# A change to a kernel

A Trainium2 kernel in raw Bass for eight cores. Each change is traced through the code before it is run; then its result is given, and at the end why.

## The inputs

From the reference program:

~~~python
D_MODEL = 2048
BATCH = 1
SEQ = 8192
DEPTH = 1
DEC_BATCH = 4
DEC_SEQ = 2048
HEAD_DIM = 128
N_HEADS_A = 8
N_KV_A = 2
N_HEADS_B = 8
D_A = N_HEADS_A * HEAD_DIM
D_KV_A = N_KV_A * HEAD_DIM
D_B = N_HEADS_B * HEAD_DIM
D_MIX = D_A + D_B
D_IN = D_A + 2 * D_KV_A + D_A + 4 * D_B
N_META = 16
GRID_W = 64
WIN_R_MAX = 8
WIN_C = 16
Q_BLOCK = 128
ROPE_THETA = 10000.0
EPS = 1e-6
def setup_inputs(seed: int = 0) -> dict:
    key = jax.random.key(seed)
    ks = jax.random.split(key, 12)
    f32 = jnp.float32
    return {
        "x_prompt": jax.random.normal(ks[0], (BATCH, SEQ, D_MODEL), f32),
        "x_sample": jax.random.normal(ks[1], (DEC_BATCH, DEC_SEQ, D_MODEL), f32),
        "meta_tokens": jax.random.normal(ks[2], (N_META, D_MODEL), f32),
        "norm_w": 1.0 + 0.02 * jax.random.normal(ks[3], (DEPTH, D_MODEL), f32),
        "w_in": jax.random.normal(ks[4], (DEPTH, D_MODEL, D_IN), f32) * D_MODEL ** -0.5,
        "q_norm_a": 1.0 + 0.02 * jax.random.normal(ks[5], (DEPTH, HEAD_DIM), f32),
        "k_norm_a": 1.0 + 0.02 * jax.random.normal(ks[6], (DEPTH, HEAD_DIM), f32),
        "q_norm_b": 1.0 + 0.02 * jax.random.normal(ks[7], (DEPTH, HEAD_DIM), f32),
        "k_norm_b": 1.0 + 0.02 * jax.random.normal(ks[8], (DEPTH, HEAD_DIM), f32),
        "rpb": 0.1 * jax.random.normal(ks[9], (DEPTH, N_HEADS_B, 2 * WIN_R_MAX - 1, 2 * WIN_C - 1), f32),
        "w_out": jax.random.normal(ks[10], (DEPTH, D_MIX, D_MODEL), f32) * D_MIX ** -0.5,
    }
~~~

## The kernel

This version passes the check below. Parts that the changes do not touch are left out, as marked.

~~~python
import contextlib
import numpy as np
import concourse.bass as bass
import concourse.mybir as mybir
from concourse.bass_utils import run_bass_kernel_spmd
F32 = mybir.dt.float32
BF16 = mybir.dt.bfloat16
ACT = mybir.ActivationFunctionType
ALU = mybir.AluOpType
AX = mybir.AxisListType
D = 2048
HD = 128
NEG = -30000.0
EPS = 1e-6
NCORES = 8
META = 12
G_QA, G_ZA, G_QB, G_KB, G_VB, G_ZB, G_OUT = 0, 6, 10, 14, 18, 22, 26
C_KV = 1024
SEQS = (
    {"tag": "p", "slots": 12, "own": 2, "nk": 64, "cls": (0, 1, 2, 2, 2, 2, 3, 4), "ncls": 5,
     "kts": [list(range(b, b + 5)) for b in range(8)]},
    {"tag": "s", "slots": 10, "own": 0, "nk": 16, "cls": (0, 1, 2, 2, 2, 2, 2, 2), "ncls": 3,
# ... lines 23 to 25 left out
    def __init__(self):
        self.steps, self.cnt, self.n = [], {}, {}
    def num(self, name):
        self.n[name] = self.n.get(name, 0) + 1
        return self.n[name] - 1
    def get(self, name):
        return self.cnt.get(name, 0)
    def add(self, kind, it, **incs):
        s = dict(it)
        s["kind"], s["at"] = kind, dict(self.cnt)
        for name, by in incs.items():
            self.cnt[name] = self.cnt.get(name, 0) + by
        self.steps.append(s)
def pipe(items, stages):
    n = len(items)
    for t in range(n + max(d for d, _ in stages)):
        for d, fn in stages:
            if 0 <= t - d < n:
                fn(items[t - d])
        yield
def vpos(seq, c):
    return (c + 51) % 64 if c < seq["nk"] else 64
def make_plan():
    P = Plan()
    groups = []
    for _ in SEQS:
        for hp in range(4):
# ... lines 53 to 56 left out
    def cast(g):
        P.add("cast", {"g": g}, dcast=16)
        cast_at[g] = P.get("dcast")
    hold = [True]
    def issue():
        if len(loaded) < len(groups):
            i = len(loaded) % (4 if len(loaded) < 4 else 2)
            g = groups[len(loaded)]
            P.add("wl", {"g": g, "slot": i, "cast": cast_at.get(g)}, **{f"dw{i}": 16})
            loaded.append((i, P.get(f"dw{i}")))
    used = [0]
    def next_w(g):
        while not hold[0] and len(loaded) < used[0] + 2 and len(loaded) < len(groups):
            issue()
        assert groups[used[0]] == g
        used[0] += 1
        return loaded[used[0] - 1]
# ... lines 74 to 76 left out
    def load(it):
        if it.get("src"):
            it["x"] = P.num("x")
            P.add("load", {**it, "bias_free": free["pr"][0]}, **{f"dxf{it['x'] % 2}": 16})
    def sq(it):
        if it.get("src"):
            P.add("sq", {**it, "pv_free": r_free[0]["pv"] if "vt" in it else P.get("pv")}, xst=3)
    def sc(it):
        if it.get("src"):
            P.add("sc", it, xb=1)
    def tr(it):
        if it.get("src"):
            it["pair"] = P.num("pair") % 2
            P.add("tr", it, xtr=1)
            it["xtr"] = P.get("xtr")
    def trev_a(it):
        if it.get("src"):
            P.add("trev", {**it, "chunks": (0, 8)})
            it["chunks"] = (8, 16)
    def trev(it):
        if it.get("src"):
            P.add("trev", {**it, "pfree": it.get("pfree", P.get("proj"))}, **{f"pr{it['pair']}": 1})
            xT[it["slot"]] = (f"pr{it['pair']}", P.get(f"pr{it['pair']}"))
    def pj(it):
        if it.get("first"):
            it["grp"]["w"] = next_w(it["grp"]["g"])
        it["pu"] = P.num("u") % 2
        P.add("pj", {**it, "w": it["grp"]["w"], "xT": xT.get(it.get("slot"))}, proj=1)
        it["proj"] = P.get("proj")
    def ev(it):
        pu = it["pu"]
        if it["what"] == "qk":
            it["k"] = P.num("k")
        if it["what"] == "z":
            P.add("zev", it, **{f"ev{pu}": 1})
        else:
            P.add("ev", it, **{f"ev{pu}": 1})
        it["ev"] = (f"ev{pu}", P.get(f"ev{pu}"))
    def rope(it):
        if it.get("rope"):
            it["r"] = P.num("rope") % 4
            it["bex_free"] = r_free[0]["bex"]
            P.add("rope", it, **{f"drope{it['r']}": 16})
            it["rope_at"] = P.get(f"drope{it['r']}")
    def kst(it):
        if it["what"] == "qk":
            P.add("kst", it, qst=4, qp={0: 1, 1: 4}.get(it["g"], 0))
            it["qst"], it["qp"] = P.get("qst"), P.get("qp")
    def qtok(it):
        if it["what"] == "qk":
            P.add("qtok", it, qr=1 if it["g"] == 0 else 0, qt=1)
    def qtr(it):
        if it["what"] == "qk":
            P.add("qtr", it, ttr=1)
            it["ttr"] = P.get("ttr")
    def qcp(it):
        if it["what"] == "qk":
            P.add("qcp", it, tcp=1)
    def kv(it):
        it["pu"] = P.num("u") % 2
        it["k"] = P.num("k")
        it["r_free"] = dict(r_free[0] if it["t"] < 13 else P.cnt)
        for name in ("sc", "pv", "xtr", "asc"):
            it["r_free"][name] = it["r_free"].get(name, 0)
        P.add("kv", {**it, "xT": xT[it["slot"]]}, proj=1)
        it["proj"] = P.get("proj")
    def vev(it):
        P.add("vev", it, vev=1)
        it["vev"] = P.get("vev")
    def kev(it):
        P.add("kev", it, **{f"ev{it['pu']}": 1})
        it["ev"] = (f"ev{it['pu']}", P.get(f"ev{it['pu']}"))
    marks = {"out": 0, "aproj": 0}
    r_free = [{}]
    free = {"sc": [0, 0], "pv": [0, 0], "zt": [0, 0], "pr": [(0, 0), (0, 0)]}
    def bproj(seq, hp, by_tile=False):
        P.add("ones_b", {"hp": hp, "pv_at": P.get("pv")})
        own, n = seq["own"], seq["slots"]
        items = []
        for name, g, slots in (("KBT", G_KB, list(range(n)) + [META]), ("VBE", G_VB, list(range(n)) + [META]),
                               ("QTB", G_QB, range(own, own + 8)), ("ZGB", G_ZB, range(own, own + 8))):
            grp = {"g": g + hp}
            for i, slot in enumerate(slots):
                items.append({"dst": name, "slot": slot, "grp": grp, "first": i == 0, "hp": hp, "j": i if name[0] in "QZ" else slot,
                              "what": {"K": "qk", "Q": "qk", "V": "v", "Z": "z"}[name[0]], "g": {"K": 3, "Q": 2}.get(name[0], 0) if name[0] in "KQ" else None,
                              "sc_free": free["sc"][hp % 2], "pv_free": free["pv"][hp % 2], "zt_free": free["zt"][hp % 2]})
        if by_tile:
            n = seq["slots"] + 1
            items = [it for pair in zip(items[:n], items[n:2 * n]) for it in pair] + items[2 * n:]
            yield from pipe(items, [(6, qtr), (0, pj), (4, qtok), (1, ev), (1, kst), (6, qcp)])
            return
        yield from pipe(items, [(3, qtr), (0, pj), (1, ev), (1, kst), (2, qtok), (3, qcp)])
    def bias(seq, hp):
        P.add("bias", {"hp": hp, "tag": seq["tag"], "ncls": seq["ncls"], "pr": free["pr"][hp % 2], "out": marks["out"]}, **{f"dbias{hp % 2}": 16})
    def battn(seq, hp, gen, inside, after):
        items = [{"b": b, "hl": hl, "hp": hp, "cls": seq["cls"][b], "kts": [META] + seq["kts"][b], "q": b} for b in range(8) for hl in range(2)]
        ready = {"dbias": P.get(f"dbias{hp % 2}"), "tcp": P.get("tcp"), "z": (P.get("ev0"), P.get("ev1"))}
        pv0 = P.get("pv")
        for n, it in enumerate(items):
            it.update(ready)
            it["pv_free"] = pv0 + max(0, n - 2)
        def bs(it):
            it["pair"] = P.num("pair") % 2
            it["i"] = P.num("b")
            P.add("bs", it, sc=1)
            it["sc"] = P.get("sc")
        def badd(it):
            P.add("badd", it, **{f"pr{it['pair']}": 1})
            it["add"] = (f"pr{it['pair']}", P.get(f"pr{it['pair']}"))
        def bexp(it):
            P.add("bexp", it, bex=1)
            it["bex"] = P.get("bex")
        def bpv(it):
            P.add("bpv", it, pv=1)
            it["pv"] = P.get("pv")
        def bfin(it):
            P.add("bfin", it, rl=1, og=1)
        done = 0
        for n, _ in enumerate(pipe(items, [(0, bs), (0, badd), (0, bexp), (1, bpv), (1, bfin)])):
            want = min(inside, (n + 1) * inside // 16)
            for _ in range(want - done):
                next(gen, None)
            done = want
        for _ in range(after):
            next(gen, None)
        free["sc"][hp % 2], free["pv"][hp % 2] = P.get("sc"), P.get("pv")
        free["pr"][hp % 2] = (P.get("pr0"), P.get("pr1"))
        P.add("zt", {"hp": hp, "pfree": marks["out"]}, **{f"dzt{hp % 2}": 16})
        free["zt"][hp % 2] = P.get(f"dzt{hp % 2}")
    def kvphase(seq):
        nk = seq["nk"]
        items = []
        for t in range(nk + 1):
            it = {"t": t, "np": 128 if t < nk else 16, "what": "qk", "g": 1, "dst": "KAT", "tag": seq["tag"], "rope": (seq["tag"], t), "vt": vpos(seq, t)}
            if t == nk and seq["tag"] == "p":
                it.update(src=("p", META), slot=10 + t % 2, plain=True)
            elif t == nk:
                it["slot"] = META
            elif seq["tag"] == "p":
                it.update(src=("xall", t), slot=10 + t % 2, plain=True)
            elif t < 10:
                it["slot"] = t
            else:
                it.update(src=("rest", t - 10), slot=8 + t % 2)
            items.append(it)
        yield from pipe(items, [(0, load), (3, tr), (5, vev), (3, trev), (5, kev), (2, rope), (5, kst), (2, sc), (1, sq), (6, qtok),
                                (7, qtr), (7, qcp), (4, kv)])
    def aproj(seq):
        P.add("qrope", {"tag": seq["tag"]}, gq=1)
        items = []
        for what, g in (("qk", G_QA), ("z", G_ZA)):
            for hp in range(4):
                grp = {"g": g + hp}
                for j in range(8):
                    items.append({"dst": "QTA" if what == "qk" else "ZGA", "slot": seq["own"] + j, "j": j, "grp": grp, "first": j == 0, "hp": hp,
                                  "what": what, "g": 0, "tag": seq["tag"], "rope": False})
        yield from pipe(items, [(4, qtr), (0, pj), (1, ev), (3, qtok), (1, kst), (4, qcp)])
    def aattn(seq):
        nk = seq["nk"]
        begin = {"begin": {name: P.get(name) for name in ("tcp", "og", "ev0", "pr0", "pr1")}}
        units = []
        for h in range(8):
            for qc in range(2):
                for u in range(nk // 3 + 1):
                    units.append({"h": h, "qc": qc, "u": u, "cs": list(range(3 * u, min(3 * u + 3, nk + 1))), "nk": nk, "end": u == nk // 3, **begin})
        def score(it):
            it["i"] = P.num("a")
            it["tri"] = P.num("tri") % 2
            P.add("as", it, asc=1)
            it["asc"] = P.get("asc")
            P.add("aexp", it, **{f"tx{it['tri']}": 1})
            it["exp"] = (f"tx{it['tri']}", P.get(f"tx{it['tri']}"))
        def apv(it):
            P.add("apv", it, pv=1)
            if it["end"]:
                P.add("aoev", {**it, "pv": P.get("pv"), "e": P.num("oe") % 2}, oev=1, rl=1, og=1)
                i = P.num("ot") % 4
                P.add("ot", {**it, "og": P.get("og"), "i": i}, **{f"dot{i}": 16})
        todo = [g for g in groups[26:34] + groups[34:50] + groups[50:58] if g not in cast_at] if seq["tag"] == "p" else []
        for n, _ in enumerate(pipe(units, [(0, score), (2, apv)])):
            if todo and n % 11 == 1:
                cast(todo.pop(0))
    def outproj(seq):
        ot = [(name, P.get(name)) for name in ("dot0", "dot1", "dot2", "dot3", "dzt0", "dzt1")]
        items = []
        for n in range(8):
            grp = {"g": G_OUT + n}
            for j in range(8):
                items.append({"what": "out", "grp": grp, "first": j == 0, "j": j, "n": n, "tag": seq["tag"], "own": seq["own"], "ot": ot})
        def xres(it):
            it["y"] = P.num("y") % 4
            P.add("xres", it, **{f"dxr{it['y']}": 16})
            it["xres"] = P.get(f"dxr{it['y']}")
        def yst(it):
            P.add("yst", it, **{f"dout{it['y']}": 16})
        yield from pipe(items, [(4, ev), (4, yst), (0, xres), (3, pj)])
    def norms(seq, ticks=1):
        slots = list(range(seq["slots"])) + ([META] if seq["tag"] == "p" else [])
        items = [{"src": (seq["tag"], s), "slot": s, "pfree": marks["aproj"]} for s in slots]
        if ticks == 1:
            yield from pipe(items, [(0, load), (3, tr), (3, trev), (2, sc), (1, sq)])
        else:
            spread = [it if n == 0 else {} for it in items for n in range(ticks)]
            yield from pipe(spread, [(8, tr), (8, trev_a), (9, trev), (6, sc), (4, sq), (0, load)])
    for seq in SEQS:
        p = seq["tag"] == "p"
        gen = bproj(seq, 0, p)
        if p:
            for i, _ in enumerate(norms(seq)):
                if i == 6:
                    P.add("rpb", {}, dcr=16)
                if i == 8:
                    issue()
                    issue()
                    hold[0] = False
                if i >= 4:
                    next(gen)
                    next(gen)
        bias(seq, 0)
        for _ in gen:
# ... lines 297 to 301 left out
        for hp in range(3):
# ... lines 303 to 310 left out
        r_free[0] = dict(P.cnt)
        gen = kvphase(seq)
        battn(seq, 3, gen, 17, 0)
        for _ in gen:
            pass
        for _ in aproj(seq):
            pass
        marks["aproj"] = P.get("proj")
        aattn(seq)
# ... lines 320 to 324 left out
        for _ in outproj(seq):
            next(gen, None)
        for _ in gen:
# ... lines 328 to 330 left out
def build_program():
    P = make_plan()
    nc = bass.Bass("TRN2", target_bir_lowering=False)
    es = contextlib.ExitStack()
    def dram(name, shape, kind="ExternalInput", dt=F32):
        return nc.dram_tensor(name, list(shape), dt, kind=kind).ap()
# ... lines 337 to 344 left out
    wbf = nc.dram_tensor("wbf", [G_OUT + 8, 128, 16 * 256], BF16).ap()
# ... lines 346 to 350 left out
    with es:
        base = (nc.sbuf_base + 63) // 64 * 64
        cursor = [base]
        def place(name, shape, dt, offset=None):
            size = int(np.prod(shape[1:])) * (4 if dt == F32 else 2)
            if offset is None:
                offset = cursor[0]
                cursor[0] += (size + 31) // 32 * 32
            return nc.alloc_sbuf_tensor_at(name, list(shape), dt, offset=offset)
        def area(size):
            cursor[0] += (size + 31) // 32 * 32
            return cursor[0] - (size + 31) // 32 * 32
        identb = place("identb", [128, 128], BF16)
# ... lines 364 to 372 left out
        qt = [place(f"qt{i}", [128, 256], BF16) for i in range(2)]
# ... lines 374 to 376 left out
        QR = {"p": place("QRp", [128, 8, 2, 128], F32, o_xt), "s": place("QRs", [128, 8, 2, 128], F32, o_xt + 10 * 4096)}
        OTB = place("OTB", [128, 8, 1024], BF16)
        o_og = area(16384)
        OGA = place("OGA", [128, 8, 1024], BF16, o_og)
# ... lines 381 to 384 left out
        xb = [place(f"xb{i}", [128, D], BF16, o_x + 16384 + 4096 * i) for i in range(2)]
        QTA = place("QTA", [128, 8, 1024], BF16, o_x)
        PT = [place(f"PT{i}", [128, 1536], BF16, o_x + 16384 + 3072 * i) for i in range(3)]
        PTB = [place(f"PTB{i}", [128, 768], BF16, o_x + 16384 + 1536 * i) for i in range(3)]
        o_r = area(66656)
        KAT = place("KAT", [128, 2, 8208], BF16, o_r)
        VAE = place("VAE", [128, 65, 2, 130], BF16, o_r + 32832)
        KBT = [place(f"KBT{i}", [128, 2, 13 * 128], BF16, o_r + 21760 * i) for i in range(2)]
        VBE = [place(f"VBE{i}", [128, 13, 2, 130], BF16, o_r + 21760 * i + 6656) for i in range(2)]
        QTB = [place(f"QTB{i}", [128, 2, 1024], BF16, o_r + 21760 * i + 13440) for i in range(2)]
        ZGB = [place(f"ZGB{i}", [128, 2, 1024], BF16, o_r + 21760 * i + 17536) for i in range(2)]
        BIAS = [place("BIAS0", [128, 5, 2, 768], BF16, o_x), place("BIAS1", [128, 5, 2, 768], BF16, o_r + 43520)]
        OTA = place("OTA", [128, 8, 1024], BF16, o_x)
        xfs = [place(f"xfs{i}", [128, D], F32, o_r + 21760 + 8192 * i) for i in range(2)]
# ... lines 399 to 407 left out
        SB = [place(f"SB{i}", [128, 768], F32, o_g + 3072 * i) for i in range(2)]
        SB3 = [place(f"SB3_{i}", [128, 768], F32, o_r + 3584 + 3072 * i) for i in range(2)]
        PTB3 = [place(f"PTB3_{i}", [128, 768], BF16, o_r + 9728 + 1536 * i) for i in range(3)]
        OE = [place(f"OE{i}", [128, 2, 2, 129], F32, o_g + 2112 * i) for i in range(2)]
# ... lines 412 to 414 left out
        psA = es.enter_context(nc.psum_tensor("psA", [128, 6, 512], F32))
        psB = es.enter_context(nc.psum_tensor("psB", [128, 2, 512], F32))
        names = ["dcast", "dcr", "sh", "wsc", "dqr", "gq", "dc", "dcp", "ini", "iniA", "dwk", "xst", "xb", "xtr", "pr0", "pr1", "tx0", "tx1", "proj", "ev0", "ev1", "vev", "qst", "qp", "qr",
                 "qt", "ttr", "tcp", "sc", "bex", "pv", "rl", "og", "asc", "oev"]
        names += [f"{n}{i}" for n in ("dxf", "dbias", "dzt") for i in range(2)] + [f"{n}{i}" for n in ("drope", "dxr", "dout", "dw", "dot") for i in range(4)]
        sem = {n: es.enter_context(nc.semaphore(n)) for n in names}
        class Engine:
            def __init__(self, e):
                self.e, self.passed = e, {}
            def wait_ge(self, name, value):
                if value > self.passed.get(name, 0):
                    self.passed[name] = value
                    self.e.wait_ge(sem[name], value)
        def proj_bank(pu):
            return psA[:, 5, :] if pu == 0 else psB[:, 0, :]
        def pair_bf(p):
            return psA[:, 2 * p:2 * p + 2, :].bitcast(BF16).rearrange("p a n -> p (a n)")
        def pair_f(p):
            return psA[:, 2 * p:2 * p + 2, :].rearrange("p a n -> p (a n)")
        psT = psB[:, 1, :].bitcast(BF16)
        psOB = psA[:, 4, 0:129]
        def pso(j):
            return psB[:, j // 2, (j % 2) * 256:(j % 2) * 256 + 129]
        def heads(t):
            return t.rearrange("p (h d) -> p h d", h=2)
        def rows(s):
            name, t = s["src"]
            src = {"xall": xall, "rest": xrest, "p": xloc["p"], "s": xloc["s"]}[name]
            return src[t * 128:(t + 1) * 128, :]
        def row_bufs(s):
            return (xfs, xbs) if s["src"][0] == "s" else (xf, xb)
        def qk_dst(s):
            if s["dst"] == "KAT":
                return KAT[:, :, s["t"] * 128:s["t"] * 128 + s["np"]]
            j = s["j"]
            if s["dst"] == "QTA":
                return QTA[:, 2 * s["hp"]:2 * s["hp"] + 2, j * 128:(j + 1) * 128]
            return (KBT if s["dst"] == "KBT" else QTB)[s["hp"] % 2][:, :, j * 128:(j + 1) * 128]
        def sync_program():
# ... lines 454 to 456 left out
            for s in P.steps:
                at = lambda n: s["at"].get(n, 0)
                kind = s["kind"]
                if kind == "load":
                    i = s["x"] % 2
                    sp.wait_ge("xb", s["x"] - 1)
                    sp.wait_ge("asc", at("asc"))
                    sp.wait_ge("pr0", s["bias_free"][0])
                    sp.wait_ge("pr1", s["bias_free"][1])
                    if s["src"][0] == "s":
                        sp.wait_ge("pv", at("pv"))
                    SP.dma_start(out=row_bufs(s)[0][i][:], in_=rows(s)).then_inc(sem[f"dxf{i}"], 16)
                elif kind == "zt":
                    hp = s["hp"]
                    sp.wait_ge("og", at("og"))
                    sp.wait_ge("proj", s["pfree"])
                    SP.dma_start_transpose(out=OTB[:, 2 * hp:2 * hp + 2, :].rearrange("p h (b t) -> p (h b) t", b=8),
                                           in_=ZGB[hp % 2][:].rearrange("p h n -> p (h n)")).then_inc(sem[f"dzt{hp % 2}"], 16)
                elif kind == "ot":
                    sp.wait_ge("og", s["og"])
                    SP.dma_start_transpose(out=OTA[:, s["h"], s["qc"] * 512:(s["qc"] + 1) * 512].rearrange("p (j t) -> p j t", j=4),
                                           in_=OGA[:, s["h"], s["qc"] * 512:(s["qc"] + 1) * 512]).then_inc(sem[f"dot{s['i']}"], 16)
                elif kind == "rpb":
                    SP.dma_start(out=rpbt[:], in_=rpbf[0:1, :].partition_broadcast(128)).then_inc(sem["dcr"], 16)
                elif kind == "qrld":
                    sp.wait_ge("proj", s["row_free"])
                    SP.dma_start(out=QR[s["tag"]][:], in_=ropes[s["tag"] + "q"][0:8, :, :, :].rearrange("j p a d -> p j a d")).then_inc(sem["dqr"], 16)
                elif kind == "rope":
# ... lines 485 to 500 left out
        def pool_program():
            po, POOL = Engine(nc.gpsimd), nc.gpsimd
            POOL.dma_start(out=identb[:], in_=identd[:, :]).then_inc(sem["dcp"], 16)
            for s in P.steps:
                at = lambda n: s["at"].get(n, 0)
                kind = s["kind"]
                if kind == "wl":
                    po.wait_ge("proj", at("proj"))
                    src = w_grp
                    if s["cast"]:
                        po.wait_ge("dcast", s["cast"])
                        src = wbf
                    POOL.dma_start(out=ws[s["slot"]][:].rearrange("p c n -> p (c n)"), in_=src[s["g"], :, :]).then_inc(sem[f"dw{s['slot']}"], 16)
                elif kind == "cast":
                    po.wait_ge("asc", at("asc"))
                    POOL.dma_start(out=wbf[s["g"], :, :], in_=w_grp[s["g"], :, :]).then_inc(sem["dcast"], 16)
                elif kind == "wkv":
                    for i in range(4):
                        po.wait_ge(f"dot{i}", at(f"dot{i}"))
                    po.wait_ge("proj", at("proj"))
                    POOL.dma_start(out=wkv[:].rearrange("p c n -> p (c n)"), in_=w_kv[:, :]).then_inc(sem["dwk"], 16)
                elif kind == "bias":
                    hp = s["hp"]
                    po.wait_ge("pr0", s["pr"][0])
                    po.wait_ge("pr1", s["pr"][1])
                    po.wait_ge("xb", at("xb"))
                    po.wait_ge("xtr", at("xtr") if hp == 1 else 0)
# ... lines 528 to 566 left out
        def act_program():
# ... lines 568 to 572 left out
            for s in P.steps:
                at = lambda n: s["at"].get(n, 0)
                kind = s["kind"]
                if kind == "sq":
                    x, i = s["x"], s["x"] % 2
                    ac.wait_ge(f"dxf{i}", 16 * (x // 2 + 1))
                    ac.wait_ge("xtr", at("xtr"))
                    ac.wait_ge("pv", s["pv_free"])
                    f, o = row_bufs(s)
                    ACTE.activation(out=o[i][:], in_=f[i][:], func=ACT.Square, accum_out=st[i][:, 0:1]).then_inc(sem["xst"], 1)
                    ac.wait_ge("xst", 3 * x + 1)
                    ACTE.activation(out=st[i][:, 1:2], in_=st[i][:, 0:1], func=ACT.Ln, scale=1.0 / D, bias=epst[:]).then_inc(sem["xst"], 1)
                    ac.wait_ge("xst", 3 * x + 2)
                    ACTE.activation(out=st[i][:, 2:3], in_=st[i][:, 1:2], func=ACT.Exp, scale=-0.5).then_inc(sem["xst"], 1)
                elif kind == "kev":
                    k = s["k"]
                    ac.wait_ge("vev", s["vev"])
                    ac.wait_ge("qt", k - 2)
                    ACTE.copy(out=wk[k % 3][:], in_=proj_bank(s["pu"])[:, 0:256]).then_inc(sem[f"ev{s['pu']}"], 1)
                elif kind == "kst":
                    k, q0 = s["k"] % 3, at("qst")
# ... lines 594 to 596 left out
                    for h in range(2):
                        hs = slice(h * 128, (h + 1) * 128)
                        ACTE.activation(out=junk[:, hs], in_=wk[k][:, hs], func=ACT.Square, accum_out=w[:, h:h + 1]).then_inc(sem["qst"], 1)
                    ac.wait_ge("qst", q0 + 2)
                    ACTE.activation(out=w[:, 2:4], in_=w[:, 0:2], func=ACT.Ln, scale=1.0 / HD, bias=epst[:]).then_inc(sem["qst"], 1)
                    ac.wait_ge("qst", q0 + 3)
                    ACTE.activation(out=w[:, 4:6], in_=w[:, 2:4], func=ACT.Exp, scale=-0.5).then_inc(sem["qst"], 1)
                elif kind == "zev":
                    ac.wait_ge("proj", s["proj"])
                    if s["dst"] == "ZGB":
                        ac.wait_ge(f"dzt{s['hp'] % 2}", s["zt_free"])
                        dst = ZGB[s["hp"] % 2][:, :, s["j"] * 128:(s["j"] + 1) * 128]
                    else:
                        for i in range(4):
                            ac.wait_ge(f"dot{i}", at(f"dot{i}"))
                        dst = OGA[:, 2 * s["hp"]:2 * s["hp"] + 2, s["j"] * 128:(s["j"] + 1) * 128]
                    ACTE.activation(out=dst, in_=heads(proj_bank(s["pu"])[:, 0:256]), func=ACT.Silu).then_inc(sem[f"ev{s['pu']}"], 1)
                elif kind == "bexp":
                    n = 128 * len(s["kts"])
                    ac.wait_ge(*s["add"])
                    ac.wait_ge("sh", 4)
                    ac.wait_ge("pv", s["pv_free"])
                    ac.wait_ge("xtr", at("xtr"))
                    ACTE.activation(out=(PTB3 if s["hp"] == 3 else PTB)[s["i"] % 3][:, 0:n], in_=(SB3 if s["hp"] == 3 else SB)[s["i"] % 2][:, 0:n], func=ACT.Exp, bias=negc[:, 1:2]).then_inc(sem["bex"], 1)
# ... lines 621 to 636 left out
        def dve_program():
# ... lines 638 to 652 left out
            for s in P.steps:
# ... lines 654 to 659 left out
                    DVE.tensor_scalar(out=o[i][:], in0=f[i][:], scalar1=st[i][:, 2:3], scalar2=None, op0=ALU.mult).then_inc(sem["xb"], 1)
# ... lines 661 to 676 left out
                elif kind == "qrope":
                    gq = sem["gq"]
# ... lines 679 to 683 left out
                    for h2 in range(2):
                        ins = DVE.tensor_tensor(out=sv[:, :, :, h2, :], in0=sv[:, :, :, h2, :],
                                                in1=gv[:, :, 1 - h2, :].unsqueeze(1).broadcast_to([128, 8, 2, 32]), op=ALU.mult)
                    ins.then_inc(gq, 1)
                elif kind == "trev":
                    dv.wait_ge("xtr", s["xtr"])
                    pr = sem[f"pr{s['pair']}"]
                    if s.get("plain"):
                        dv.wait_ge("proj", s["pfree"])
                        DVE.tensor_copy(out=xnT[:, s["slot"], :, :].rearrange("p c t -> p (c t)"), in_=pair_bf(s["pair"])).then_inc(pr, 1)
                    else:
                        c0, c1 = s.get("chunks", (0, 16))
                        dv.wait_ge("proj", s.get("pfree", 0))
                        ins = DVE.tensor_tensor(out=xnT[:, s["slot"], c0:c1, :], in0=pair_bf(s["pair"]).rearrange("p (c t) -> p c t", c=16)[:, c0:c1, :],
                                                in1=normw[:, c0:c1].unsqueeze(2).broadcast_to([128, c1 - c0, 128]), op=ALU.mult)
                        if c1 == 16:
                            ins.then_inc(pr, 1)
                elif kind == "ones_b":
                    if s["hp"] < 2:
                        dv.wait_ge("pv", s["pv_at"])
                        DVE.memset(VBE[s["hp"]][:, :, :, 128:129], 1.0)
                elif kind == "ev":
                    src = proj_bank(s["pu"])[:, 0:256]
                    done = sem[f"ev{s['pu']}"]
                    dv.wait_ge("proj", s["proj"])
                    if s["what"] == "qk":
                        dv.wait_ge("qt", s["k"] - 2)
                        DVE.tensor_copy(out=wk[s["k"] % 3][:], in_=src).then_inc(done, 1)
                    elif s["what"] == "v":
                        dv.wait_ge("pv", s["pv_free"])
                        DVE.tensor_copy(out=VBE[s["hp"] % 2][:, s["slot"], :, 0:128], in_=heads(src)).then_inc(done, 1)
# ... lines 715 to 737 left out
                        ins.then_inc(sem["qt"], 1)
# ... lines 739 to 743 left out
                    DVE.tensor_tensor(out=heads(q[:]), in0=heads(wt1[b][:]), in1=rs, op=ALU.mult).then_inc(sem["qt"], 1)
                elif kind == "qcp":
# ... lines 746 to 749 left out
                    elif s["dst"] == "KAT":
                        dv.wait_ge("sc", s["r_free"]["sc"])
                        dv.wait_ge("pv", s["r_free"]["pv"])
                        dv.wait_ge("xtr", s["r_free"]["xtr"])
                    else:
                        dv.wait_ge("xtr", at("xtr"))
                    m = s.get("np", 128)
                    DVE.tensor_copy(out=qk_dst(s), in_=heads(psT[:, 0:256])[:, :, 0:m]).then_inc(sem["tcp"], 1)
                elif kind == "badd":
                    n, i = 128 * len(s["kts"]), s["i"]
                    dv.wait_ge("sc", s["sc"])
                    dv.wait_ge(f"dbias{s['hp'] % 2}", s["dbias"])
                    dv.wait_ge("bex", i - 1)
                    for y in range(4):
                        dv.wait_ge(f"dout{y}", at(f"dout{y}"))
                    DVE.tensor_tensor(out=(SB3 if s["hp"] == 3 else SB)[i % 2][:, 0:n], in0=pair_f(s["pair"])[:, 0:n], in1=BIAS[s["hp"] % 2][:, s["cls"], s["hl"], 0:n],
                                      op=ALU.add).then_inc(sem[f"pr{s['pair']}"], 1)
                elif kind == "bfin":
                    z = ZGB[s["hp"] % 2][:, s["hl"], s["b"] * 128:(s["b"] + 1) * 128]
                    dv.wait_ge("pv", s["pv"])
                    dv.wait_ge("ev0", s["z"][0])
                    dv.wait_ge("ev1", s["z"][1])
                    dv.wait_ge("og", at("og"))
                    DVE.reciprocal(out=rl[:, 0:1], in_=psOB[:, 128:129]).then_inc(sem["rl"], 1)
                    dv.wait_ge("rl", at("rl") + 1)
                    DVE.scalar_tensor_tensor(out=z, in0=psOB[:, 0:128], scalar=rl[:, 0:1], in1=z, op0=ALU.mult, op1=ALU.mult).then_inc(sem["og"], 1)
                elif kind == "aoev":
                    o = OE[s["e"]]
# ... lines 778 to 789 left out
                    ins.then_inc(sem["og"], 1)
        def pe_program():
            pe, PE = Engine(nc.tensor), nc.tensor
            pe.wait_ge("dcp", 16)
            for s in P.steps:
                at = lambda n: s["at"].get(n, 0)
                kind = s["kind"]
                if kind == "tr":
                    p = s["pair"]
                    pe.wait_ge(f"pr{p}", at(f"pr{p}"))
                    pe.wait_ge("tx0", at("tx0"))
                    pe.wait_ge("tx1", at("tx1"))
                    pe.wait_ge("xb", s["x"] + 1)
                    for c in range(16):
                        ins = PE.transpose(out=pair_bf(p)[:, c * 128:(c + 1) * 128], in_=row_bufs(s)[1][s["x"] % 2][:, c * 128:(c + 1) * 128], identity=identb[:])
                    ins.then_inc(sem["xtr"], 1)
                elif kind in ("pj", "kv"):
                    pu = s["pu"]
                    pe.wait_ge(f"ev{pu}", at(f"ev{pu}"))
                    pe.wait_ge("tx1" if pu == 0 else "oev", at("tx1") if pu == 0 else at("oev"))
                    if kind == "kv":
                        pe.wait_ge("dwk", at("dwk"))
# ... lines 812 to 823 left out
                    for c in range(16):
# ... lines 825 to 828 left out
                        ins = PE.matmul(proj_bank(pu)[:, 0:n], lhsT=lhs, rhs=w[:, c, :], start=(c == 0), stop=(c == 15))
                    ins.then_inc(sem["proj"], 1)
                elif kind == "qtr":
                    pe.wait_ge("qt", s["k"] + 1)
                    pe.wait_ge("tcp", at("tcp"))
                    pe.wait_ge("oev", at("oev"))
                    for h in range(2):
                        ins = PE.transpose(out=psT[:, h * 128:(h + 1) * 128], in_=qt[s["k"] % 2][:, h * 128:(h + 1) * 128], identity=identb[:])
                    ins.then_inc(sem["ttr"], 1)
                elif kind == "bs":
                    p, hl, b, i = s["pair"], s["hl"], s["b"], s["hp"] % 2
                    pe.wait_ge(f"pr{p}", at(f"pr{p}"))
                    pe.wait_ge("tx0", at("tx0"))
                    pe.wait_ge("tx1", at("tx1"))
                    pe.wait_ge("tcp", s["tcp"])
                    for n, kt in enumerate(s["kts"]):
                        ins = PE.matmul(pair_f(p)[:, n * 128:(n + 1) * 128], lhsT=KBT[i][:, hl, kt * 128:(kt + 1) * 128],
                                        rhs=QTB[i][:, hl, b * 128:(b + 1) * 128], start=True, stop=True)
                    ins.then_inc(sem["sc"], 1)
# ... lines 848 to 857 left out
                    ins.then_inc(sem["pv"], 1)
# ... lines 859 to 883 left out
                    ins.then_inc(sem["pv"], 1)
# ... lines 885 to 890 left out
N_INI = 7
def _rope_tables(rows, cols):
    half = 64
    inv = (10000.0 ** (-np.arange(0, half, 2, dtype=np.float32) / half)).astype(np.float32)
    ar = rows.astype(np.float32)[:, None] * inv[None, :]
    ac = cols.astype(np.float32)[:, None] * inv[None, :]
    cr, sr, cc, sc = np.cos(ar), np.sin(ar), np.cos(ac), np.sin(ac)
    C = np.concatenate([cr, cr, cc, cc], axis=1)
    S = np.concatenate([-sr, sr, -sc, sc], axis=1)
    return np.stack([C, S], axis=1).astype(np.float32)
def _tile_rope(T):
    p = np.arange(128)
    return _rope_tables(2 * T + p // 64, p % 64)
def _meta_rope():
    r = np.zeros((128,), np.int64) - 1
    c = np.arange(128) % 16
    return _rope_tables(r, c)
def _tables(tag, rows, tiles, copied, rpb):
    seq = SEQS[0] if tag == "p" else SEQS[1]
# ... lines 910 to 912 left out
    for b in range(8):
        if seq["cls"].index(seq["cls"][b]) != b:
            continue
        T = tiles[seq["own"] + b]
        qr, qc = 2 * T + p[None, :] // 64, p[None, :] % 64
# ... lines 918 to 928 left out
_NC_CACHE = {}
def kernel(x_prompt, x_sample, meta_tokens, norm_w, w_in, q_norm_a, k_norm_a, q_norm_b, k_norm_b, rpb, w_out):
# ... lines 931 to 942 left out
    def tile(xs, t):
        return xs[t * 128:(t + 1) * 128]
# ... lines 945 to 974 left out
    for i in range(NCORES):
# ... lines 976 to 978 left out
        for j in range(8):
            T = 15 - j if hi else j
# ... lines 981 to 983 left out
~~~

## The check

Each version is built for the chip and then run in the instruction-level simulator with its race detector on. The run must end, and the outputs must be finite and agree with the reference within bounds. A version can fail by a data race, a semaphore race, a deadlock, NaN or inf, wrong values, a read of memory that it has not written, or a refusal by the build. The simulator fills memory that was never written with NaN and refuses most reads of bytes that still belong to an earlier tile.

## Change 1, to the kernel above

~~~diff
--- before.py
+++ after.py
@@ -148,7 +148,7 @@
         it["ev"] = (f"ev{it['pu']}", P.get(f"ev{it['pu']}"))
     marks = {"out": 0, "aproj": 0}
     r_free = [{}]
-    free = {"sc": [0, 0], "pv": [0, 0], "zt": [0, 0], "pr": [(0, 0), (0, 0)]}
+    free = {"sc": [0, 0], "pv": [0, 0], "xtr": [0, 0], "pr": [(0, 0), (0, 0)]}
     def bproj(seq, hp, by_tile=False):
         P.add("ones_b", {"hp": hp, "pv_at": P.get("pv")})
         own, n = seq["own"], seq["slots"]
@@ -158,8 +158,8 @@
             grp = {"g": g + hp}
             for i, slot in enumerate(slots):
                 items.append({"dst": name, "slot": slot, "grp": grp, "first": i == 0, "hp": hp, "j": i if name[0] in "QZ" else slot,
-                              "what": {"K": "qk", "Q": "qk", "V": "v", "Z": "z"}[name[0]], "g": {"K": 3, "Q": 2}.get(name[0], 0) if name[0] in "KQ" else None,
-                              "sc_free": free["sc"][hp % 2], "pv_free": free["pv"][hp % 2], "zt_free": free["zt"][hp % 2]})
+                              "on_act": by_tile and name == "VBE", "what": {"K": "qk", "Q": "qk", "V": "v", "Z": "z"}[name[0]], "g": {"K": 3, "Q": 2}.get(name[0], 0) if name[0] in "KQ" else None,
+                              "sc_free": free["sc"][hp % 2], "pv_free": free["pv"][hp % 2], "xtr_free": free["xtr"][hp % 2]})
         if by_tile:
             n = seq["slots"] + 1
             items = [it for pair in zip(items[:n], items[n:2 * n]) for it in pair] + items[2 * n:]
@@ -201,8 +201,11 @@
             next(gen, None)
         free["sc"][hp % 2], free["pv"][hp % 2] = P.get("sc"), P.get("pv")
         free["pr"][hp % 2] = (P.get("pr0"), P.get("pr1"))
-        P.add("zt", {"hp": hp, "pfree": marks["out"]}, **{f"dzt{hp % 2}": 16})
-        free["zt"][hp % 2] = P.get(f"dzt{hp % 2}")
+        o = {"src": "ZGB", "hp": hp, "pair": P.num("pair") % 2, "pfree": marks["out"]}
+        P.add("tr", {**o, "og": P.get("og")}, xtr=1)
+        o["xtr"] = P.get("xtr")
+        P.add("trev", o, **{f"pr{o['pair']}": 1})
+        free["xtr"][hp % 2] = P.get("xtr")
     def kvphase(seq):
         nk = seq["nk"]
         items = []
@@ -250,14 +253,19 @@
             P.add("apv", it, pv=1)
             if it["end"]:
                 P.add("aoev", {**it, "pv": P.get("pv"), "e": P.num("oe") % 2}, oev=1, rl=1, og=1)
-                i = P.num("ot") % 4
-                P.add("ot", {**it, "og": P.get("og"), "i": i}, **{f"dot{i}": 16})
+                if (it["h"], it["qc"]) != (7, 1):
+                    i = P.num("ot") % 4
+                    P.add("ot", {**it, "og": P.get("og"), "i": i}, **{f"dot{i}": 16})
         todo = [g for g in groups[26:34] + groups[34:50] + groups[50:58] if g not in cast_at] if seq["tag"] == "p" else []
         for n, _ in enumerate(pipe(units, [(0, score), (2, apv)])):
             if todo and n % 11 == 1:
                 cast(todo.pop(0))
+        o = {"src": "OGA", "pair": P.num("pair") % 2}
+        P.add("tr", {**o, "og": P.get("og")}, xtr=1)
+        o["xtr"] = P.get("xtr")
+        P.add("trev", o, **{f"pr{o['pair']}": 1})
     def outproj(seq):
-        ot = [(name, P.get(name)) for name in ("dot0", "dot1", "dot2", "dot3", "dzt0", "dzt1")]
+        ot = [(name, P.get(name)) for name in ("dot0", "dot1", "dot2", "dot3", "pr0", "pr1")]
         items = []
         for n in range(8):
             grp = {"g": G_OUT + n}
@@ -273,8 +281,9 @@
     def norms(seq, ticks=1):
         slots = list(range(seq["slots"])) + ([META] if seq["tag"] == "p" else [])
         items = [{"src": (seq["tag"], s), "slot": s, "pfree": marks["aproj"]} for s in slots]
-        if ticks == 1:
-            yield from pipe(items, [(0, load), (3, tr), (3, trev), (2, sc), (1, sq)])
+        if ticks == 2:
+            spread = [it if n == 0 else {} for it in items for n in range(ticks)]
+            yield from pipe(spread, [(6, tr), (6, trev), (5, sc), (3, sq), (0, load)])
         else:
             spread = [it if n == 0 else {} for it in items for n in range(ticks)]
             yield from pipe(spread, [(8, tr), (8, trev_a), (9, trev), (6, sc), (4, sq), (0, load)])
@@ -282,15 +291,14 @@
         p = seq["tag"] == "p"
         gen = bproj(seq, 0, p)
         if p:
-            for i, _ in enumerate(norms(seq)):
-                if i == 6:
+            for i, _ in enumerate(norms(seq, 2)):
+                if i == 12:
                     P.add("rpb", {}, dcr=16)
-                if i == 8:
+                if i == 16:
                     issue()
                     issue()
                     hold[0] = False
-                if i >= 4:
-                    next(gen)
+                if i >= 8:
                     next(gen)
         bias(seq, 0)
         for _ in gen:
@@ -392,7 +400,7 @@
         KBT = [place(f"KBT{i}", [128, 2, 13 * 128], BF16, o_r + 21760 * i) for i in range(2)]
         VBE = [place(f"VBE{i}", [128, 13, 2, 130], BF16, o_r + 21760 * i + 6656) for i in range(2)]
         QTB = [place(f"QTB{i}", [128, 2, 1024], BF16, o_r + 21760 * i + 13440) for i in range(2)]
-        ZGB = [place(f"ZGB{i}", [128, 2, 1024], BF16, o_r + 21760 * i + 17536) for i in range(2)]
+        ZGB = [place(f"ZGB{i}", [128, 8, 256], BF16, o_r + 21760 * i + 17536) for i in range(2)]
         BIAS = [place("BIAS0", [128, 5, 2, 768], BF16, o_x), place("BIAS1", [128, 5, 2, 768], BF16, o_r + 43520)]
         OTA = place("OTA", [128, 8, 1024], BF16, o_x)
         xfs = [place(f"xfs{i}", [128, D], F32, o_r + 21760 + 8192 * i) for i in range(2)]
@@ -416,7 +424,7 @@
         psB = es.enter_context(nc.psum_tensor("psB", [128, 2, 512], F32))
         names = ["dcast", "dcr", "sh", "wsc", "dqr", "gq", "dc", "dcp", "ini", "iniA", "dwk", "xst", "xb", "xtr", "pr0", "pr1", "tx0", "tx1", "proj", "ev0", "ev1", "vev", "qst", "qp", "qr",
                  "qt", "ttr", "tcp", "sc", "bex", "pv", "rl", "og", "asc", "oev"]
-        names += [f"{n}{i}" for n in ("dxf", "dbias", "dzt") for i in range(2)] + [f"{n}{i}" for n in ("drope", "dxr", "dout", "dw", "dot") for i in range(4)]
+        names += [f"{n}{i}" for n in ("dxf", "dbias") for i in range(2)] + [f"{n}{i}" for n in ("drope", "dxr", "dout", "dw", "dot") for i in range(4)]
         sem = {n: es.enter_context(nc.semaphore(n)) for n in names}
         class Engine:
             def __init__(self, e):
@@ -431,7 +439,8 @@
             return psA[:, 2 * p:2 * p + 2, :].bitcast(BF16).rearrange("p a n -> p (a n)")
         def pair_f(p):
             return psA[:, 2 * p:2 * p + 2, :].rearrange("p a n -> p (a n)")
-        psT = psB[:, 1, :].bitcast(BF16)
+        def psT(k):
+            return psB[:, 1, :].bitcast(BF16)[:, (k % 2) * 256:(k % 2) * 256 + 256]
         psOB = psA[:, 4, 0:129]
         def pso(j):
             return psB[:, j // 2, (j % 2) * 256:(j % 2) * 256 + 129]
@@ -466,12 +475,6 @@
                     if s["src"][0] == "s":
                         sp.wait_ge("pv", at("pv"))
                     SP.dma_start(out=row_bufs(s)[0][i][:], in_=rows(s)).then_inc(sem[f"dxf{i}"], 16)
-                elif kind == "zt":
-                    hp = s["hp"]
-                    sp.wait_ge("og", at("og"))
-                    sp.wait_ge("proj", s["pfree"])
-                    SP.dma_start_transpose(out=OTB[:, 2 * hp:2 * hp + 2, :].rearrange("p h (b t) -> p (h b) t", b=8),
-                                           in_=ZGB[hp % 2][:].rearrange("p h n -> p (h n)")).then_inc(sem[f"dzt{hp % 2}"], 16)
                 elif kind == "ot":
                     sp.wait_ge("og", s["og"])
                     SP.dma_start_transpose(out=OTA[:, s["h"], s["qc"] * 512:(s["qc"] + 1) * 512].rearrange("p (j t) -> p j t", j=4),
@@ -515,6 +518,7 @@
                     po.wait_ge("asc", at("asc"))
                     POOL.dma_start(out=wbf[s["g"], :, :], in_=w_grp[s["g"], :, :]).then_inc(sem["dcast"], 16)
                 elif kind == "wkv":
+                    po.wait_ge("xtr", at("xtr"))
                     for i in range(4):
                         po.wait_ge(f"dot{i}", at(f"dot{i}"))
                     po.wait_ge("proj", at("proj"))
@@ -584,6 +588,10 @@
                     ACTE.activation(out=st[i][:, 1:2], in_=st[i][:, 0:1], func=ACT.Ln, scale=1.0 / D, bias=epst[:]).then_inc(sem["xst"], 1)
                     ac.wait_ge("xst", 3 * x + 2)
                     ACTE.activation(out=st[i][:, 2:3], in_=st[i][:, 1:2], func=ACT.Exp, scale=-0.5).then_inc(sem["xst"], 1)
+                elif kind == "ev" and s.get("on_act"):
+                    ac.wait_ge("proj", s["proj"])
+                    ac.wait_ge("pv", s["pv_free"])
+                    ACTE.copy(out=VBE[s["hp"] % 2][:, s["slot"], :, 0:128], in_=heads(proj_bank(s["pu"])[:, 0:256])).then_inc(sem[f"ev{s['pu']}"], 1)
                 elif kind == "kev":
                     k = s["k"]
                     ac.wait_ge("vev", s["vev"])
@@ -604,9 +612,10 @@
                 elif kind == "zev":
                     ac.wait_ge("proj", s["proj"])
                     if s["dst"] == "ZGB":
-                        ac.wait_ge(f"dzt{s['hp'] % 2}", s["zt_free"])
-                        dst = ZGB[s["hp"] % 2][:, :, s["j"] * 128:(s["j"] + 1) * 128]
+                        ac.wait_ge("xtr", s["xtr_free"])
+                        dst = heads(ZGB[s["hp"] % 2][:, s["j"], :])
                     else:
+                        ac.wait_ge("xtr", at("xtr"))
                         for i in range(4):
                             ac.wait_ge(f"dot{i}", at(f"dot{i}"))
                         dst = OGA[:, 2 * s["hp"]:2 * s["hp"] + 2, s["j"] * 128:(s["j"] + 1) * 128]
@@ -688,7 +697,12 @@
                 elif kind == "trev":
                     dv.wait_ge("xtr", s["xtr"])
                     pr = sem[f"pr{s['pair']}"]
-                    if s.get("plain"):
+                    if s["src"] == "ZGB":
+                        dv.wait_ge("proj", s["pfree"])
+                        DVE.tensor_copy(out=OTB[:, 2 * s["hp"]:2 * s["hp"] + 2, :].rearrange("p h t -> p (h t)"), in_=pair_bf(s["pair"])).then_inc(pr, 1)
+                    elif s["src"] == "OGA":
+                        DVE.tensor_copy(out=OTA[:, 7, 512:1024], in_=pair_bf(s["pair"])[:, 0:512]).then_inc(pr, 1)
+                    elif s.get("plain"):
                         dv.wait_ge("proj", s["pfree"])
                         DVE.tensor_copy(out=xnT[:, s["slot"], :, :].rearrange("p c t -> p (c t)"), in_=pair_bf(s["pair"])).then_inc(pr, 1)
                     else:
@@ -702,7 +716,7 @@
                     if s["hp"] < 2:
                         dv.wait_ge("pv", s["pv_at"])
                         DVE.memset(VBE[s["hp"]][:, :, :, 128:129], 1.0)
-                elif kind == "ev":
+                elif kind == "ev" and not s.get("on_act"):
                     src = proj_bank(s["pu"])[:, 0:256]
                     done = sem[f"ev{s['pu']}"]
                     dv.wait_ge("proj", s["proj"])
@@ -754,7 +768,7 @@
                     else:
                         dv.wait_ge("xtr", at("xtr"))
                     m = s.get("np", 128)
-                    DVE.tensor_copy(out=qk_dst(s), in_=heads(psT[:, 0:256])[:, :, 0:m]).then_inc(sem["tcp"], 1)
+                    DVE.tensor_copy(out=qk_dst(s), in_=heads(psT(s["k"]))[:, :, 0:m]).then_inc(sem["tcp"], 1)
                 elif kind == "badd":
                     n, i = 128 * len(s["kts"]), s["i"]
                     dv.wait_ge("sc", s["sc"])
@@ -765,7 +779,7 @@
                     DVE.tensor_tensor(out=(SB3 if s["hp"] == 3 else SB)[i % 2][:, 0:n], in0=pair_f(s["pair"])[:, 0:n], in1=BIAS[s["hp"] % 2][:, s["cls"], s["hl"], 0:n],
                                       op=ALU.add).then_inc(sem[f"pr{s['pair']}"], 1)
                 elif kind == "bfin":
-                    z = ZGB[s["hp"] % 2][:, s["hl"], s["b"] * 128:(s["b"] + 1) * 128]
+                    z = ZGB[s["hp"] % 2][:, s["b"], s["hl"] * 128:(s["hl"] + 1) * 128]
                     dv.wait_ge("pv", s["pv"])
                     dv.wait_ge("ev0", s["z"][0])
                     dv.wait_ge("ev1", s["z"][1])
@@ -799,9 +813,18 @@
                     pe.wait_ge(f"pr{p}", at(f"pr{p}"))
                     pe.wait_ge("tx0", at("tx0"))
                     pe.wait_ge("tx1", at("tx1"))
-                    pe.wait_ge("xb", s["x"] + 1)
-                    for c in range(16):
-                        ins = PE.transpose(out=pair_bf(p)[:, c * 128:(c + 1) * 128], in_=row_bufs(s)[1][s["x"] % 2][:, c * 128:(c + 1) * 128], identity=identb[:])
+                    if s["src"] in ("ZGB", "OGA"):
+                        pe.wait_ge("og", s["og"])
+                    else:
+                        pe.wait_ge("xb", s["x"] + 1)
+                    for c in range(4 if s["src"] == "OGA" else 16):
+                        if s["src"] == "ZGB":
+                            blk = ZGB[s["hp"] % 2][:, c % 8, (c // 8) * 128:(c // 8) * 128 + 128]
+                        elif s["src"] == "OGA":
+                            blk = OGA[:, 7, 512 + c * 128:512 + (c + 1) * 128]
+                        else:
+                            blk = row_bufs(s)[1][s["x"] % 2][:, c * 128:(c + 1) * 128]
+                        ins = PE.transpose(out=pair_bf(p)[:, c * 128:(c + 1) * 128], in_=blk, identity=identb[:])
                     ins.then_inc(sem["xtr"], 1)
                 elif kind in ("pj", "kv"):
                     pu = s["pu"]
@@ -830,10 +853,10 @@
                     ins.then_inc(sem["proj"], 1)
                 elif kind == "qtr":
                     pe.wait_ge("qt", s["k"] + 1)
-                    pe.wait_ge("tcp", at("tcp"))
+                    pe.wait_ge("tcp", s["k"] - 1)
                     pe.wait_ge("oev", at("oev"))
                     for h in range(2):
-                        ins = PE.transpose(out=psT[:, h * 128:(h + 1) * 128], in_=qt[s["k"] % 2][:, h * 128:(h + 1) * 128], identity=identb[:])
+                        ins = PE.transpose(out=psT(s["k"])[:, h * 128:(h + 1) * 128], in_=qt[s["k"] % 2][:, h * 128:(h + 1) * 128], identity=identb[:])
                     ins.then_inc(sem["ttr"], 1)
                 elif kind == "bs":
                     p, hl, b, i = s["pair"], s["hl"], s["b"], s["hp"] % 2
~~~

### Trace

1. The diff in order.
 - `free` and the items: "zt" becomes "xtr"; V items of the by-tile pass get `on_act`.
 - End of `battn`: the ZGB→OTB DMA transpose becomes a PE `tr` into a psA pair plus a DVE `trev`.
 - `aattn`: block (7,1) of OGA goes the same way into OTA.
 - `outproj`: `dzt0/1` become `pr0/pr1`.
 - `norms`: two ticks per item, and the driver does one `next` from i=8.
 - ZGB becomes [128, 8, 256], same bytes; the `dzt` semaphores go.
 - `psT(k)`: two 256-element bf16 slices of `psB[:, 1, :]`.
 - SP loses `zt`; `wkv` and `zev` wait on `xtr`.
 - ACT evacuates V; `trev`, `ev`, `qcp`, `bfin` and `tr` follow.
 - `qtr` waits `tcp` at `s["k"] - 1`, where it waited `at("tcp")`.

2. `norms(seq, 2)`. Item x occupies tick 2x: load 2x, sq 2x+3, sc 2x+5, tr and trev 2x+6. Does sq overwrite `xb[x%2]` too early? tr(x-2) is at tick 2x+2, before sq at 2x+3, and `ac.wait_ge("xtr", at("xtr"))` covers it. K of slot s is projected at i=2s+8 and V at 2s+9, after trev at 2s+6. META (s=12) has trev at 30 and pj at 32, the latter reached when the generator is drained. QTB first needs a weight at g=26, after `hold` clears at i=16. Padding dicts `{}` fail `it.get("src")`. Closed.

3. V on ACT. `heads(proj_bank(pu)[:, 0:256])` into VBE columns 0:128 is a legal ACT copy from PSUM to SBUF; DVE's `ones_b` writes column 128 only. K units use pu 0 and V units pu 1, so `ev1` changes from ACT (V) to DVE/ACT (Q, Z). Each `pj` waits for the previous `ev` of its bank, so the increments are serial. Does bpv see finished V? The last V is unit 25, and the PE's unit 27 waits for that `ev1`. The DVE branch excludes `on_act`. Closed.

4. ZGB transpose. `zev` writes `heads(ZGB[..][:, j, :])`, block j with two heads of 128. `bfin` uses `[:, b, hl*128:...]`, the same place. `tr` takes block c%8 and head c//8 into columns c*128; c=0 is (b0,h0), c=8 is (b0,h1), c=15 is (b7,h1). OTB viewed as `p (h t)` has h*1024 + b*128 + t, equal to c*128 + t. Sixteen outputs of 256 bytes fill 4 KiB, two banks. `tr` waits `og` after all 16 bfin, plus `pr{p}`, `tx0`, `tx1`. Later `bs` in that pair waits `at("pr")`, which includes this trev. OTB reuse is held by `dv.wait_ge("proj", s["pfree"])`. Closed.

5. ZGB reuse. `xtr_free` is taken after the tr of the same parity. KAT and VAE later lie over ZGB0 and ZGB1. kv(13), the first whose VAE position is 0, is at kvphase tick 17; battn advances 17 ticks (0..16) and then adds its tr, so tr precedes kv(13) on the PE. The TensorEngine page of the Trainium skill states that MATMULs complete in program order, and a transpose is a MATMUL there; a vev that follows its kv's `proj` therefore comes after the read. Vev's waits are left out. KAT's qcp additionally has the `r_free` `xtr` wait. Closed on the printed lines.

6. OGA's last block. `tr` waits `og` after the last aoev, and `tx0/tx1` free the triples. Four outputs, c=0..3, fill `[:, 0:512]`, and OTA[:, 7, 512:1024] has 512 columns. OTA lies on QTA, but all scores precede tr on the PE. The `dot` values are counted by the plan, so 15 DMAs are consistent. The pj lines that consume `ot` are partly left out. `wkv` and `zev` wait `xtr`, closing reuse of OGA.

7. `psT(k)`. `psB` is [128, 2, 512] F32, so `psB[:, 1, :]` is 2048 bytes, exactly one bank. k even takes bytes 0..511, k odd 512..1023. Byte overlap: qtr(k) reuses the half of k-2, and `tcp >= k-1` means copies 0..k-2 are done. The bytes are safe. Does the neighbour's copy still share the bank?

8. By-tile run. K number k is item 2k: qtok at g=2k+4, qcp and qtr at g=2k+6. At g=6: qtr(0), pj(6), qtok(1), then qcp(0) on the DVE. At g=8: qtr(1). Its waits are `qt` for qtok(1), `tcp >= 0`, which emits nothing, and `oev`, 0. On the DVE qcp(0) stands after qtok(1), so the `qt` wait can be met just as qcp(0) begins reading columns 0:256 of bank 1. qtr(1) then writes columns 256:512 of that bank, on all 128 partitions.

9. Could another PE wait order qcp(k-1) before qtr(k)? Between them the PE runs pj(2k+4) and pj(2k+5). The latter waits `ev1` from item 2k+3, a V copy on ACT; the former waits `ev0` from item 2k+2, whose DVE copy is at g=2k+3, before qcp(k-1) at 2k+4. Neither follows the copy. In the other `bproj` pipe, qtok(k) is at tick k+2 with qcp(k-1) after it, and qtr(k) is at k+3; pj(k+2) waits no later `ev` than ev(k), at k+1. In kvphase, qtok(k) and qcp(k-1) are both at tick k+6, qtr(k) at k+7; the PE's tr there waits `xb` from sc(k+4), which stands before that qcp. A middle trip, k=20: qtr(20) waits `tcp >= 19`, and copy 19 is the 20th. Nothing orders the pair.

10. The rule. The PSUM page of the Trainium skill says two engines on one bank and quadrant at once collide even in disjoint columns, and that the guard must go by bank. The old `at("tcp")` was that guard. The printed sharing of the pairs in 0-3 and of proj in psA 5 and psB 0 is guarded by whole banks, and the split `trev_a` reads one bank of a pair already written. An intervening pj of 16 matmuls often gives the short copy time to finish. It does not order it, and when DVE lags, the `qt` release starts both together.

11. Weighing. The ZGB and OGA transposes, the ACT copy and the slower norms schedule close. The remaining fault is qtr(k) writing bank psB[1] while qcp(k-1) may read it, possible from k=1 on. The bytes are disjoint, so a checker working by bytes alone would let it through; one that counts bank conflicts meets it in the first projection pass. The forecast is a data race through a PSUM bank conflict, with a pass as the alternative.

Verdict before the run: it fails with a data race (chance of passing: 40 in 100).

### Result

The version failed with a data race.

~~~text
PsumBankConflict: PSUM bank conflict (core 0): PE WRITE(psB) and the earlier DVE READ(psB) both use PSUM bank 7, partitions 0-31, and nothing orders them: the earlier instruction is DVE instruction #74 and engine PE is only synchronized with DVE instructions through #73.
Prior Instruction I-7870 : DVE TensorCopy out=[dt.bfloat16@KBT0_82_set+1024:[[3328, 128], [1664, 2], [1, 128]]] in=[dt.bfloat16@psB_set+1024:[[2048, 128], [1, 256]]]  update:S[tcp]++1
Current Instruction I-13479 :  PE Matmult out=[dt.bfloat16@psB_set+1280:[[2048, 128], [1, 128]]] in=[dt.bfloat16@identb_43_set:[[128, 128], [1, 128]], dt.bfloat16@qt1_58_set:[[256, 128], [1, 128]]] start_tensor_calc=True stop_tensor_calc=True is_transpose=True tile_size=(128, 128) tile_position=(0, 0) 
~~~

## Trying a fix

Steps 7 to 11 found this fault. Bank 7 is `psB[:, 1, :]`: instruction #74 is a copy into `KBT0` reading at 1024, PE writes at 1280 and is synchronized only through #73. `qtr` must again wait for all `k` earlier copies; distinct halves cannot replace that.

~~~diff
--- before.py
+++ after.py
@@ -854,5 +854,5 @@
                 elif kind == "qtr":
                     pe.wait_ge("qt", s["k"] + 1)
-                    pe.wait_ge("tcp", s["k"] - 1)
+                    pe.wait_ge("tcp", s["k"])
                     pe.wait_ge("oev", at("oev"))
                     for h in range(2):
~~~

Copies are numbered like `k`, so `tcp >= k` orders copies 0 to k-1 before qtr(k). In every printed pipe qcp(k-1) is planned before qtr(k), and it needs nothing from qtr(k), so no deadlock arises. `ttr` orders the opposite direction. The alternating halves stay. The remaining risk is a second fault that the first hid, in the ZGB or OGA transposes or in waits on left-out lines; the traced orders there make a pass likely. Chance of passing: 84 in 100.

The patched version passed the check.

The run confirms that waiting for all earlier copies removes the conflict and that no second fault follows under the check; nothing was run on a chip. The patch cures the fault and adds no order beyond what the shared bank needs. It gives up the slack of one copy between transpose and copy: the halves of `psT(k)` remain but overlap nothing. Another place to mend is `psT` itself, with halves in two banks. All eight banks already have users in the printed code, so the moved half would also have to be ordered against the other accesses to its new bank.

## Why change 1 failed

The rule, from the PSUM page of the Trainium skill: two engines on one bank and quadrant must be ordered, even in disjoint columns. Before the change, `at("tcp")` gave that order, since it counted every earlier copy at each transpose.

A chip would be harmed if the accesses overlap: that page gives `PSUM_COLLISION`, status 1004 and wrong reads.

The trace in hindsight. The forecast was right, by the true cause. Step 7's question and step 10's rule decided it: the bytes of the two halves are disjoint, the bank is shared, and the `tcp` wait is one copy short.

Step 9, "Between them the PE runs pj(2k+4) and pj(2k+5)", leaves out a wait for the early pairs of the first pass. The PE's `tr` of x=k+4 also runs there, before qtr(k), and waits `xb` for an `sc` that the DVE issues after qcp(k-1). That orders k=1 to 8; the last x is 12.

Step 11, "possible from k=1 on", is therefore false: the first open pair is k=9, copy 8 against transpose 9, which is the pair reported.

Step 8's example, "qtr(1) then writes columns 256:512 of that bank" while qcp(0) reads, is false for the same reason.

The result settles the doubt whether the check counts bank conflicts. Steps 5 and 6 rested partly on left-out vev and pj lines; the patched version passed with the ZGB and OGA transposes in place, and no second fault showed.

To carry over. When a PSUM staging area is split to loosen a wait by one buffer, check that the halves lie in different banks or different quadrants. Where they share both, order each engine's access to one half against the other engine's access to the other half. To find where a missing order first shows, look for the first trip at which no other wait on that engine happens to order the pair.
